# A transformer layer: attention, gated recurrence, convolved MLP, gated embedding, normalisation

A Trainium2 kernel in raw Bass, and a series of changes to it. Each change is traced through the code, then its result is given.

The layer's weights stream as units through three slots of `raw`: the sync queue loads them, the Scalar engine rounds each into `w_hi`, the Vector engine puts the remainder into `w_lo`, and the Tensor engine sums three products per block. The semaphores `raw_full`, `whi_ready`, `wlo_ready` and `unit_done` pass each slot round that circle. The opening transposes the rows of `x`, sums their squares into `stat` and runs throwaway matmuls in `keep_warm`. Among the weight units the engines place the rounds of the recurrent mixer and then 48 softmax steps, whose probabilities the Pool engine scales. The MLP's up projection runs partly in hardware loops with counts offset by the trip number, and every hand-over between engines is a counted semaphore.

## The inputs

The reference program's inputs, by name, type and shape:

~~~text
x: float32 [1, 512, 1024]
p: float32 [1, 1, 512, 256]
rel_bias: float32 [12, 32]
norm_mix: float32 [1, 1024]
w_in: float32 [1, 1024, 3840]
w_out: float32 [1, 1024, 1024]
lower_bounds: float32 [1, 512]
hgrn_gnorm: float32 [1, 64]
norm_ffn: float32 [1, 1024]
w_up: float32 [1, 1024, 5632]
conv_w: float32 [1, 3, 5632]
conv_b: float32 [1, 5632]
w_down: float32 [1, 2816, 1024]
norm_ple: float32 [1, 1024]
w_pe: float32 [1, 256, 1024]
w_pg: float32 [1, 1024, 1024]
norm_final: float32 [1024]
~~~

## The kernel

This version passes the check below. Parts that the changes do not touch are left out, as marked.

~~~python
from contextlib import ExitStack
import numpy as np
import concourse.bass as bass
from concourse import mybir
ALU = mybir.AluOpType
ACT = mybir.ActivationFunctionType
F32 = mybir.dt.float32
F32R = mybir.dt.float32r
I32 = mybir.dt.int32
P = 128
SEQ = 512
D = 1024
KT = D // P
TT = SEQ // P
HEAD = 64
FF = 2816
FT = FF // P
PLE = 256
EPS = 1e-6
N_BUCKETS = 32
MAX_DISTANCE = 2048
HEADS = 12
PAIRS = HEADS // 2
B_HEADS = 4
LEVELS = 9
MASKED_LEVELS = 6
HALF_LEVEL = 7
TABLE = SEQ + P
LOG_FLOOR = float(np.log(1e-30))
SCALE = HEAD ** -0.5
NEG_BIG = -1e30
A_Q, A_K, A_V, B_Q, B_Z, B_I, B_G, C_Q, C_K, C_V = 0, 3, 6, 9, 13, 17, 19, 21, 24, 27
UNITS = []
GROUPS = []
def _unit(matrix, k0, nk, c0, nc=P):
    UNITS.append((matrix, k0, nk, c0, nc))
def _group(kind, index):
    GROUPS.append((kind, index, len(UNITS) - 1))
# ... lines 39 to 54 left out
PROJ = len(UNITS)
# ... lines 56 to 58 left out
UP = len(UNITS)
# ... lines 60 to 64 left out
DOWN = len(UNITS)
# ... lines 66 to 69 left out
PE_UNITS = len(UNITS)
for _c in range(2):
    _unit("w_pe", 0, PLE // P, _c * 512, 512)
PG = len(UNITS)
# ... lines 74 to 76 left out
N_UNITS = len(UNITS)
UP_PEELED, UP_ROUND = 8, 6
UP_PAIRS = UP_ROUND // 2
UP_ROUNDS = (2 * FT - UP_PEELED) // UP_ROUND
assert UP_PEELED + UP_ROUNDS * UP_ROUND == 2 * FT
RAW = 3
SPLIT = 3
TURN_LAG, VALUE_LAG = 4, 5
PROBS = 5
V_UNITS = [g[2] for g in GROUPS if g[0] == "v"]
ROUND_SLOT, ROUND_SLOTS = 9, 9
ROUNDS = 2 * (LEVELS + 1)
def rounds_in(slot):
    return [n for n in range(ROUNDS) if ROUND_SLOT + n * ROUND_SLOTS // ROUNDS == slot]
def fills_of(n):
    return [n] if n // 2 < LEVELS else [2 * n - 2 * LEVELS, 2 * n - 2 * LEVELS + 1]
def kept_after(fill):
    return fill + 1 + min(max(fill - 2 * HALF_LEVEL + 1, 0), 2)
FILLS = 2 * LEVELS + 4
B_OUT_SLOT = ROUND_SLOT + ROUND_SLOTS
STEPS = HEADS * TT
TICKS = STEPS + TURN_LAG
TICK_SLOTS = range(B_OUT_SLOT + 1, B_OUT_SLOT + 1 + TICKS // TT)
def tick_places(slot):
    return {PROJ - 1: (4, 5, 6, 7), PROJ: (1, 3, 4, 6), PROJ + 1: (0, 1, 2, 3)}.get(slot, (1, 3, 5, 7))
LAST_VALUES = 4
def values_place(slot):
    return 2
def ticks_in(slot):
    return [TT * TICK_SLOTS.index(slot) + i for i in range(TT)] if slot in TICK_SLOTS else []
def ticks_before_values(slot):
    here = sum(k <= values_place(slot) for k in tick_places(slot)) if slot in TICK_SLOTS else 0
    return TT * sum(s < slot for s in TICK_SLOTS) + here
def split_late(slot):
    return TICK_SLOTS[0] < slot < PROJ - 1
def tile_of(n):
    return TT - 1 - n % TT
# ... lines 114 to 119 left out
def shape_constants():
    square = np.concatenate([np.eye(P), np.ones((P, P)), np.kron(np.eye(2), np.ones((HEAD, HEAD))), np.eye(P)[::-1]], 1)
    onehot = np.zeros((N_BUCKETS, TABLE))
    extra = np.full((HEADS, TABLE), NEG_BIG)
# ... lines 124 to 136 left out
    return {
        "c_square": square.astype(np.float32),
        "c_onehot": onehot.astype(np.float32),
        "c_extra": extra.astype(np.float32),
        "c_masks": np.concatenate(masks, 1).astype(np.int32),
    }
def build(nc, a, out):
    bias_dram = nc.dram_tensor("bias_table", [HEADS, TABLE], F32, kind="Internal").ap()
    with ExitStack() as ctx:
        def sb(name, shape, dt=F32, stack=ctx):
            return stack.enter_context(nc.sbuf_tensor(name, shape, dt))
        def sem(name):
            return ctx.enter_context(nc.semaphore(name))
# ... lines 150 to 153 left out
        w_hi = sb("w_hi", [P, SPLIT, 1024], F32R)
        w_lo = sb("w_lo", [P, SPLIT, 1024], F32R)
        square = sb("square", [P, 4 * P])
        ident, ones, half_ones, flip = (square[:, i * P:(i + 1) * P] for i in range(4))
        vec_cols = sb("vec_cols", [P, 4 * KT + 1])
        conv_cols = sb("conv_cols", [P, 4, 2 * FT])
# ... lines 160 to 166 left out
        mixing = ExitStack()
        q_both = sb("q_both", [P, 3, 2, SEQ], F32R, mixing)
        k_both = sb("k_both", [P, 3, 2, SEQ], F32R, mixing)
        k_lo = sb("k_lo", [P, 3, SEQ], F32R, mixing)
# ... lines 171 to 200 left out
        conv_rows = sb("conv_rows", [2 * FT, 4, P], F32, setup)
        rel_t = sb("rel_t", [N_BUCKETS, HEADS], F32, setup)
        onehot = sb("onehot", [N_BUCKETS, TABLE], F32, setup)
        extra = sb("extra", [HEADS, TABLE], F32, setup)
        table = sb("table", [HEADS, TABLE], F32, setup)
        setup.close()
        conv_g = sb("conv_g", [P, 3, SEQ])
        conv_v = sb("conv_v", [P, 3, SEQ])
        p_hi = sb("p_hi", [P, 2, SEQ], F32R)
        p_lo = sb("p_lo", [P, 2, SEQ], F32R)
        mlp = ExitStack()
        act_hi = sb("act_hi", [P, FT, SEQ], F32R, mlp)
        act_lo = sb("act_lo", [P, FT, SEQ], F32R, mlp)
        mlp.close()
        pe_out = sb("pe_out", [P, KT, SEQ])
        y_rows = sb("y_rows", [P, TT, D])
        gain_row = sb("gain_row", [P, D])
        p_rows = conv_g[:, 0:2, :].rearrange("p a n -> p (a n)").rearrange("p (t c) -> p t c", t=TT)
        banks = [ctx.enter_context(nc.psum_tensor(f"bank{i}", [P, 512], F32)) for i in range(8)]
        acc, score, turned, outs = banks[0:2], banks[2:4], banks[4:6], banks[6:8]
        PE_BANK = (2, 3, 6, 7)
        HALF_BANKS = ((banks[3], banks[7]), (banks[4], banks[5]))
        raw_full = [sem(f"raw_full{i}") for i in range(RAW)]
        blank_ready = sem("blank_ready")
        whi_ready, wlo_ready, unit_done = sem("whi_ready"), sem("wlo_ready"), sem("unit_done")
        acc_taken = sem("acc_taken")
        ident_in, square_in, masks_in, vec_in, conv_in, table_in = (
            sem(s) for s in ("ident_in", "square_in", "masks_in", "vec_in", "conv_in", "table_in"))
        x_in = [sem(f"x_in{t}") for t in range(TT)]
        filled = sem("filled")
        vec_turned, vec_ready, conv_turned, conv_ready = (
            sem(s) for s in ("vec_turned", "vec_ready", "conv_turned", "conv_ready"))
        x_kept_dve, x_kept_act = sem("x_kept_dve"), sem("x_kept_act")
        table_sum, table_ready, table_out = sem("table_sum"), sem("table_ready"), sem("table_out")
        x_turned, x_ready, sq_ready, sumsq_ready = (sem(s) for s in ("x_turned", "x_ready", "sq_ready", "sumsq_ready"))
        h_hi_ready, h_lo_ready = sem("h_hi_ready"), sem("h_lo_ready")
        rows_squared, newton, diag_ready, row_spread, r_ready = (
            sem(s) for s in ("rows_squared", "newton", "diag_ready", "row_spread", "r_ready"))
        squares_summed, root_chain, root_ready = sem("squares_summed"), sem("root_chain"), sem("root_ready")
        v_turned, v_ready = sem("v_turned"), sem("v_ready")
        z_chain, kin_arg, log_f, g_ready, kin_ready = (sem(s) for s in ("z_chain", "kin_arg", "log_f", "g_ready", "kin_ready"))
        f_ready, tot_ready, corner_zero = sem("f_ready"), sem("tot_ready"), sem("corner_zero")
        gate_ready, bq_ready = sem("gate_ready"), sem("bq_ready")
        qk_ready, b_spread = sem("qk_ready"), sem("b_spread")
        b_scored, b_kept, b_out, b_squared = (sem(s) for s in ("b_scored", "b_kept", "b_out", "b_squared"))
        b_summed, b_var, b_ln, b_rstd, b_newton = (sem(s) for s in ("b_summed", "b_var", "b_ln", "b_rstd", "b_newton"))
        b_normed, b_gated, b_hi_ready, b_mixed = (sem(s) for s in ("b_normed", "b_gated", "b_hi_ready", "b_mixed"))
# ... lines 248 to 264 left out
        GROUP_OF = {g[2]: i for i, g in enumerate(GROUPS)}
        GROUP_AT = {(g[0], g[1]): i for i, g in enumerate(GROUPS)}
# ... lines 267 to 272 left out
        def tot_at(level):
            return 1024 - (2048 >> level)
        def tot_of(level, pair, to):
            t = b_f if level == 0 else b_tot
            first = pair * 1024 + (0 if level == 0 else tot_at(level))
            return bass.AP(tensor=t[:, 0, :].tensor, offset=t[:, 0, :].offset + first + to[0], ap=[[2048, P], *to[1]])
        def kq_of(pair, to):
            return bass.AP(tensor=b_kq[:, 0, 0, :].tensor, offset=b_kq[:, 0, 0, :].offset + pair * 1024, ap=[[4096, P], *to])
        ATT_AT = {(b, b): b for b in range(TT)}
        ATT_AT.update({(0, 1): 4, (2, 3): 5, (0, 2): 6, (0, 3): 7, (1, 2): 8, (1, 3): 9})
        def values_before_tick(m):
            return sum(ticks_before_values(u + 1) <= m for u in V_UNITS)
        w_dram = {name: a[name][0] for name in ("w_in", "w_out", "w_up", "w_down", "w_pe", "w_pg")}
        @block.sync
        def _(sp):
            def load_unit(u, rnd=0):
                name, k0, nk, c0, ncol = UNITS[u]
                if u >= RAW:
                    sp.wait_ge(wlo_ready, rnd * UP_ROUND + (u - RAW + 1))
                src = w_dram[name][k0 * P:(k0 + nk) * P, bass.ds(rnd * (UP_PAIRS * P) + c0, ncol)]\
                    .rearrange("(k p) c -> p k c", p=P)
                dst = raw[:, u % RAW, 0:nk * ncol].rearrange("p (k c) -> p k c", c=ncol)
                sp.dma_start(dst, src).then_inc(raw_full[u % RAW], 16)
            sp.dma_start(square[:, 0:P], a["c_square"][:, 0:P]).then_inc(ident_in, 16)
            for t in range(TT):
                sp.dma_start(x_rows[:, t, :], a["x"][0, t * P:(t + 1) * P, :]).then_inc(x_in[t], 16)
            load_unit(0)
            load_unit(1)
            sp.dma_start(square[:, P:4 * P], a["c_square"][:, P:4 * P]).then_inc(square_in, 16)
            load_unit(2)
            sp.dma_start(conv_rows[:, 0:3, :], a["conv_w"][0].rearrange("t (b p) -> b t p", p=P)).then_inc(conv_in, 16)
            sp.dma_start(conv_rows[:, 3, :], a["conv_b"][0].rearrange("(b p) -> b p", p=P)).then_inc(conv_in, 16)
            sp.dma_start(rel_t[:, :], a["rel_bias"].rearrange("h b -> b h"), allow_slow_non_contiguous=True).then_inc(table_in, 16)
            sp.dma_start(onehot[:, :], a["c_onehot"]).then_inc(table_in, 16)
            sp.dma_start(extra[:, :], a["c_extra"]).then_inc(table_in, 16)
            sp.dma_start(masks[:, :], a["c_masks"]).then_inc(masks_in, 16)
            for u in range(3, UP + UP_PEELED):
                load_unit(u)
            with sp.Fori(0, UP_ROUNDS, 1) as rnd:
                for u in range(UP + UP_PEELED, UP + UP_PEELED + UP_ROUND):
                    load_unit(u, rnd)
            for u in range(DOWN, N_UNITS):
                load_unit(u)
                if u == DOWN + RAW:
                    sp.wait_ge(prod_ready, FT)
                    sp.dma_start(p_rows, a["p"][0, 0].rearrange("(t p) c -> p t c", p=P)).then_inc(p_in, 16)
                if u == PG + RAW:
                    sp.wait_ge(unit_done, PE_UNITS)
                    sp.dma_start(gain_row[:, :], a["norm_final"].rearrange("(o d) -> o d", o=1).to_broadcast([P, D]))\
                      .then_inc(gain_in, 16)
            for t, done, count in ((0, y_dve, 1), (1, y_act, 1), (2, y_dve, 2), (3, y_act, 2)):
                sp.wait_ge(done, count)
                sp.dma_start(out[0, t * P:(t + 1) * P, :], y_rows[:, t, :]).then_inc(stored, 16)
            sp.wait_ge(stored, 16 * TT)
        @block.tensor
        def _(pe):
            def products(bank, slot, k, nc_cols, c, x_hi, x_lo, first, last):
                at = k * nc_cols + c
                hi, lo = w_hi[:, slot, at:at + P], w_lo[:, slot, at:at + P]
                pe.matmul(bank, hi, x_hi, start=first, stop=False)
                pe.matmul(bank, hi, x_lo, start=False, stop=False)
                return pe.matmul(bank, lo, x_hi, start=False, stop=last)
            def wait_h(stage, k):
                pe.wait_ge(h_lo_ready, stage * KT + k + 1)
            def begin_unit(u, group, rnd=0):
                pe.wait_ge(wlo_ready, rnd * UP_ROUND + (u + 1))
                if group >= 2:
                    wait_taken(pe, group - 2, rnd)
            def sum_squares(stage):
                pe.wait_ge(sumsq_ready, KT * stage)
                pe.matmul(turned[0][:, :], ones, sumsq[:, :], start=True, stop=True).then_inc(squares_summed, 1)
            def spread_row():
                pe.wait_ge(diag_ready, 1)
                pe.matmul(turned[1][:, :], ones, scratch[:, 0, :], start=True, stop=True).then_inc(row_spread, 1)
            def b_round(n):
                level, pair = n // 2, n % 2
# ... lines 349 to 358 left out
                if level <= MASKED_LEVELS:
                    for c in range(2 * TT):
                        for half in range(2):
                            at = (2 * c + half) * HEAD
                            mm = pe.matmul(bank[half * HEAD:(half + 1) * HEAD, c * HEAD:(c + 1) * HEAD],
                                           keys[:, at:at + HEAD], queries[:, at:at + HEAD], start=True, stop=True)
                elif level == HALF_LEVEL:
                    for b in range(TT):
                        for hh in range(2):
                            at = hh * SEQ + b * P
                            mm = pe.matmul(bank[hh * HEAD:(hh + 1) * HEAD, b * HEAD:(b + 1) * HEAD],
                                           keys[:, at:at + HEAD], queries[:, at + HEAD:at + P], start=True, stop=True)
                elif level == HALF_LEVEL + 1:
                    for c in range(TT):
                        at = 2 * c * P
                        mm = pe.matmul(bank[:, c * P:(c + 1) * P], keys[:, at:at + P], queries[:, at + P:at + 2 * P],
                                       start=True, stop=True)
                else:
                    for hh, fill in enumerate(fills):
                        at = hh * SEQ
                        for jb in range(2):
                            mm = pe.matmul(score[fill % 2][:, 2 * jb * P:2 * (jb + 1) * P],
                                           keys[:, at + jb * P:at + (jb + 1) * P], queries[:, at + 2 * P:at + 4 * P],
                                           start=True, stop=True)
                        if hh == 0:
                            mm.then_inc(b_scored, 1)
                mm.then_inc(b_scored, 1)
            def b_values(pair):
                pe.wait_ge(b_kept, kept_after(FILLS - 1))
                pe.wait_ge(b_spread, 4)
                pe.wait_ge(corner_zero, 1)
                pe.wait_ge(v_ready, pair + 1)
                for ib in range(TT):
# ... lines 392 to 398 left out
            def b_norm_sum(pair):
                pe.wait_ge(b_squared, pair + 1)
                pe.wait_ge(v_ready, sum(u + 1 <= B_OUT_SLOT for u in V_UNITS))
                pe.matmul(turned[1 - pair][:, :], half_ones, b_f[:, pair, SEQ:2 * SEQ], start=True, stop=True)\
                  .then_inc(b_summed, 1)
            def turn_values(unit):
                g = V_UNITS.index(unit)
                wait_taken(pe, GROUP_OF[unit])
                steps_turned = ticks_before_values(unit + 1) - TURN_LAG
                if steps_turned > 0:
                    pe.wait_ge(probs_t_ready, min(steps_turned, STEPS))
                if g:
                    pe.wait_ge(v_ready, g)
                for t in range(TT):
                    mm = pe.transpose(turned[0][:, t * P:(t + 1) * P], v_t[:, t * P:(t + 1) * P], ident)
                mm.then_inc(v_turned, 1)
            def step_score(n):
# ... lines 416 to 423 left out
                rows = slice(hh * HEAD, (hh + 1) * HEAD)
                pe.matmul(score[n % 2][:, 0:keys], q_both[:, pair % 3, hh, queries], k_both[:, pair % 3, hh, 0:keys],
                          start=True, stop=False)
                pe.matmul(score[n % 2][:, 0:keys], q_both[rows, pair % 3, hh, queries], k_lo[rows, pair % 3, 0:keys],
                          start=False, stop=True).then_inc(scored, 1)
            def step_turn(n):
                pe.wait_ge(normed, n + 1)
# ... lines 431 to 439 left out
            def step_values(n):
                head, i = n // TT, tile_of(n)
                pair, rows = head // 2, slice((head % 2) * HEAD, (head % 2 + 1) * HEAD)
                pe.wait_ge(probs_t_ready, n + 1)
                if n % (2 * TT) == 0:
                    pe.wait_ge(v_ready, 2 + pair + 1)
                    if pair < 2:
                        pe.wait_ge(b_normed, pair + 1)
                    else:
                        pe.wait_ge(mix_ready, pair - 1)
                for jb in range(i + 1):
                    mm = pe.matmul(outs[pair % 2][rows, i * P:(i + 1) * P], v_tok[:, pair % 3, jb, rows],
                                   probs_t[:, n % 4, jb * P:(jb + 1) * P], start=(jb == 0), stop=(jb == i))
                mm.then_inc(weighted, 1)
# ... lines 454 to 457 left out
                    step_values(m - VALUE_LAG)
                if m < STEPS:
                    step_score(m)
            def mixers(slot, k):
                for at, n in zip((1, 4, 6), rounds_in(slot)):
                    if k == at:
                        b_round(n)
                if slot == B_OUT_SLOT:
                    if k == 1:
                        b_values(0)
                    if k == 4:
                        b_values(1)
                if slot == B_OUT_SLOT + 1 and k == 2:
                    b_norm_sum(0)
                if slot == B_OUT_SLOT + 1 and k == 4:
                    b_norm_sum(1)
                for at, m in zip(tick_places(slot), ticks_in(slot)):
                    if k == at:
                        tick(m)
                if slot == TICK_SLOTS[-1] and k == LAST_VALUES:
                    step_values(STEPS - 1)
                if slot - 1 in V_UNITS and k == values_place(slot):
                    turn_values(slot - 1)
            def keep_warm(count):
                for _ in range(count):
                    pe.matmul(banks[5][:, :], q_both[:, 0, 1, 0:P], q_both[:, 0, 0, :], start=True, stop=True)
            pe.wait_ge(blank_ready, 1)
            keep_warm(7)
            pe.wait_ge(ident_in, 16)
            for t in range(TT):
                pe.wait_ge(x_in[t], 16)
                if t >= 2:
                    pe.wait_ge(x_kept_dve, t - 1)
                    pe.wait_ge(x_kept_act, t - 1)
                for f in range(KT):
                    bank = banks[(2, 3, 6, 7)[t % 2 * 2 + f // 4]]
                    mm = pe.transpose(bank[:, f % 4 * P:(f % 4 + 1) * P], x_rows[:, t, f * P:(f + 1) * P], ident)
                    if f % 4 == 3:
                        mm.then_inc(x_turned, 1)
                keep_warm((5, 3, 2, 8)[t])
                if t == 2:
                    pe.wait_ge(vec_in, 16 * 5)
                    pe.transpose(banks[4][:, 0:4 * KT + 1], vec_rows[:, :], ident[0:4 * KT + 1, 0:4 * KT + 1])\
                      .then_inc(vec_turned, 1)
            def turn_conv():
                pe.wait_ge(conv_in, 16 * 2)
                pe.wait_ge(vec_ready, 1)
                for c in range(4):
                    mm = pe.transpose(banks[4][:, c * 2 * FT:(c + 1) * 2 * FT], conv_rows[:, c, :], ident[0:2 * FT, 0:2 * FT])
                mm.then_inc(conv_turned, 1)
            def look_up_bias():
                pe.wait_ge(table_in, 16 * 3)
                pe.matmul(outs[0][0:HEADS, :], rel_t[:, :], onehot[:, 0:512], start=True, stop=True)
                pe.matmul(outs[1][0:HEADS, 0:TABLE - 512], rel_t[:, :], onehot[:, 512:TABLE], start=True, stop=True)\
                  .then_inc(table_sum, 1)
            for u in range(PROJ):
                begin_unit(u, GROUP_OF[u])
                for k in range(KT):
                    if u == 0:
                        wait_h(0, k)
                    if u == 1 and k == 5:
                        pe.wait_ge(square_in, 16)
                        spread_row()
# ... lines 521 to 533 left out
            for u in range(PROJ, UP):
# ... lines 535 to 544 left out
                if u == PROJ + 1:
                    pe.wait_ge(mix_ready, PAIRS)
                    for v in (PROJ, PROJ + 1):
                        products(acc[v % 2][:, :], v % SPLIT, KT - 1, P, 0, *mixed(KT - 1), False, True).then_inc(unit_done, 1)
                if not early:
                    mm.then_inc(unit_done, 1)
# ... lines 551 to 584 left out
            for u in range(PE_UNITS, PG):
# ... lines 586 to 588 left out
                for c in range(4):
# ... lines 590 to 592 left out
                    for k in range(2):
                        mm = products(banks[PE_BANK[f % 4]][:, :], u % SPLIT, k, 512, c * P, p_hi[:, k, :], p_lo[:, k, :], k == 0, k == 1)
                    mm.then_inc(unit_done if c == 3 else pe_done, 1)
                if u == PE_UNITS:
                    sum_squares(2)
            def turn_result(f):
# ... lines 599 to 601 left out
                for t in range(TT):
                    mm = pe.transpose(banks[(2, 3, 6)[f % 3]][:, t * P:(t + 1) * P], x_t[:, f, t * P:(t + 1) * P], ident)
                mm.then_inc(y_turned, 1)
            for f in range(KT - 1):
# ... lines 606 to 637 left out
        def _(act):
# ... lines 639 to 644 left out
            def split_hi(u, rnd=0):
                _, _, nk, _, ncol = UNITS[u]
                act.wait_ge(raw_full[u % RAW], rnd * (16 * UP_ROUND // RAW) + 16 * (u // RAW + 1))
                if u >= SPLIT:
                    act.wait_ge(unit_done, rnd * UP_ROUND + (u - SPLIT + 1))
                act.activation(w_hi[:, u % SPLIT, 0:nk * ncol], raw[:, u % RAW, 0:nk * ncol], ACT.Copy)\
                   .then_inc(whi_ready, 1)
            def gain_x(stage, f):
                act.activation(h_hi[:, f, :], x_t[:, f, :], ACT.Copy, scale=vec_cols[:, stage * KT + f:stage * KT + f + 1])\
                   .then_inc(h_hi_ready, 1)
# ... lines 655 to 664 left out
            def spread():
                act.wait_ge(row_spread, 1)
                act.activation(r_row[:, :], turned[1][:, :], ACT.Copy).then_inc(r_ready, 1)
# ... lines 668 to 718 left out
            def split_piece(slot, n):
# ... lines 720 to 727 left out
                if kind == "q":
                    act.activation(q_both[own, i % 3, n, :], scratch[own, 0, :], ACT.Copy).then_inc(q_hi_ready, 1)
                else:
                    act.activation(k_both[own, i % 3, n, :], scratch[own, 1, :], ACT.Copy).then_inc(k_hi_ready, 1)
            def key_of(h):
                act.wait_ge(kin_arg, h + 1)
                part = b_kin[:, h // 2, (h % 2) * SEQ:(h % 2 + 1) * SEQ]
                act.activation(part, part, ACT.Exp, scale=-1.0).then_inc(kin_ready, 1)
            def forget_of(h):
                act.wait_ge(g_ready, h + 1)
                part = b_f[:, h // 2, (h % 2) * SEQ:(h % 2 + 1) * SEQ]
                act.activation(part, part, ACT.Exp).then_inc(f_ready, 1)
# ... lines 740 to 746 left out
            def b_square(pair):
                act.wait_ge(b_out, pair + 1)
                act.activation(b_f[:, pair, SEQ:2 * SEQ], outs[pair][:, :], ACT.Square).then_inc(b_squared, 1)
# ... lines 750 to 764 left out
            def square_result(f):
                act.wait_ge(y_kept, f + 1)
                square_block(f, banks[(2, 3, 6)[f % 3]], range(TT))
            def load_bias(pair):
                act.dma_start(bias[:, pair % 2, :, :], bias_of(pair)).then_inc(bias_in[pair % 2], 16)
# ... lines 770 to 780 left out
            def bias_of(pair):
                return bass.AP(tensor=bias_dram.tensor, offset=2 * pair * TABLE, ap=[[1, P], [TABLE, 2], [1, SEQ]])
            def mixers(slot):
# ... lines 784 to 793 left out
                    b_square(1)
                for i, m in enumerate(ticks_in(slot)):
                    if m % (2 * TT) == 0 and 2 * TT <= m < (PAIRS - 1) * 2 * TT:
                        act.wait_ge(logits, m)
                        load_bias(m // (2 * TT) + 1)
                    if 0 <= m - TURN_LAG < STEPS:
                        step_keep(m - TURN_LAG)
                    if m < STEPS:
                        step_exp(m)
                    if slot == B_OUT_SLOT + 1 and i in (1, 2):
                        b_rstd_of(i - 1)
                    if slot < PROJ - 1:
                        split_piece(slot, i)
                if ROUND_SLOT <= slot < PROJ - 1:
                    for n in range(len(rounds_in(slot) or ticks_in(slot)), 2):
                        split_piece(slot, n)
            def square_rows(t):
                act.wait_ge(x_in[t], 16)
                if t:
                    act.wait_ge(rows_squared, t)
                act.activation(scratch[:, 2:4, :].rearrange("p a n -> p (a n)"), x_rows[:, t, :], ACT.Square,
                               accum_out=stat[:, 0, t:t + 1]).then_inc(rows_squared, 1)
            for t in range(TT):
                if t == 0:
                    square_rows(0)
                if t == 3:
                    act.wait_ge(vec_turned, 1)
                    act.activation(vec_cols[:, :], banks[4][:, 0:4 * KT + 1], ACT.Copy, scale=-0.5).then_inc(vec_ready, 1)
                    split_hi(0)
                act.wait_ge(x_turned, 2 * t + 2)
                act.activation(x_t[:, 4:8, t * P:(t + 1) * P],
                               banks[(3, 7)[t % 2]][:, :].rearrange("p (f c) -> p f c", f=4), ACT.Copy).then_inc(x_kept_act, 1)
            act.wait_ge(x_kept_act, TT)
            act.wait_ge(x_kept_dve, TT)
            act.wait_ge(vec_ready, 1)
            for f in range(KT):
                gain_x(0, f)
            split_hi(1)
            for t in range(1, TT):
                square_rows(t)
            act.wait_ge(filled, 1)
            def beside_unit(u):
                beside = u == PROJ + 1
                kind = GROUPS[GROUP_OF[u - 1]][0] if u - 1 in GROUP_OF else None
                if beside:
                    mixers(u)
                if kind == "x":
                    take(GROUP_OF[u - 1])
                if u == UP + 1:
                    root(1)
                    act.preload_act_table(ACT.Silu)
                if u == PROJ - 1:
                    for n in range(2):
                        split_piece(u, n)
                if u + 2 < N_UNITS:
                    split_hi(u + 2)
                if u == PE_UNITS:
                    act.preload_act_table_set("natural_log_exp_and_others")
                if u == 1:
                    spread()
                if u == PE_UNITS + 1:
                    root(2)
                    act.preload_act_table(ACT.Sigmoid)
                if 2 <= u < 2 + B_HEADS:
                    key_of(u - 2)
                    forget_of(u - 2)
                if kind not in (None, "x"):
                    take(GROUP_OF[u - 1])
                if u == ROUND_SLOT + 1:
                    act.preload_act_table_set("natural_log_exp_and_others")
                if u == 3:
                    act.wait_ge(conv_turned, 1)
                    act.activation(conv_cols[:, :, :], banks[4][:, 0:8 * FT].rearrange("p (c b) -> p c b", c=4),
                                   ACT.Copy).then_inc(conv_ready, 1)
                if u == 6:
                    act.wait_ge(table_ready, 2)
                    act.dma_start(bias_dram, table[:, :]).then_inc(table_out, 16)
                if u <= PROJ and not beside:
                    mixers(u)
                if u == DOWN + 10:
                    act.wait_ge(p_turned, 1)
                    for c in range(2):
                        act.activation(p_hi[:, c, :], turned[c][:, :], ACT.Copy).then_inc(p_hi_ready, 1)
                if PE_UNITS <= u < PG:
                    for c in range(4):
                        f = 4 * (u - PE_UNITS) + c
                        if c < 3:
                            act.wait_ge(pe_done, 3 * (u - PE_UNITS) + c + 1)
                        else:
                            act.wait_ge(unit_done, u + 1)
                        act.activation(pe_out[:, f, :], banks[PE_BANK[f % 4]][:, :], ACT.Copy).then_inc(pe_kept, 1)
                if PG + 1 < u < N_UNITS - 1:
                    square_result(u - 2 - PG)
# ... lines 887 to 898 left out
            def square_half(h):
                act.wait_ge(half_turned, 2 * h + 2)
                square_block(KT - 1, HALF_BANKS[h][1], (2 * h, 2 * h + 1))
            def guess_half(h):
                v, guess = stat[:, 1, 2 * h:2 * h + 2], stat[:, 2, 2 * h:2 * h + 2]
                act.wait_ge(mean_ready, h + 1)
                act.activation(guess, v, ACT.Ln).then_inc(y_ln, 1)
                act.wait_ge(y_ln, h + 1)
                act.activation(guess, guess, ACT.Exp, scale=-0.5).then_inc(y_guess, 1)
            def scale_half(h):
                t = 2 * h + 1
                act.wait_ge(half_kept, h + 1)
                act.wait_ge(y_rstd, 3 * (h + 1))
                act.activation(y_rows[:, t, :], y_rows[:, t, :], ACT.Copy, scale=stat[:, 0, t:t + 1]).then_inc(y_act, 1)
            sigmoid_half(0)
            square_result(KT - 3)
            square_result(KT - 2)
            square_half(0)
            sigmoid_half(1)
            act.preload_act_table_set("natural_log_exp_and_others")
            guess_half(0)
            scale_half(0)
            square_half(1)
            guess_half(1)
            scale_half(1)
        @block.vector
        def _(dve):
            dve.memset(q_both[:, 0, :, :].bitcast(F32), 0.0).then_inc(blank_ready, 1)
            def split_lo(u, rnd=0):
                _, _, nk, _, ncol = UNITS[u]
                dve.wait_ge(whi_ready, rnd * UP_ROUND + (u + 1))
                dve.tensor_tensor(w_lo[:, u % SPLIT, 0:nk * ncol], raw[:, u % RAW, 0:nk * ncol],
                                  w_hi[:, u % SPLIT, 0:nk * ncol].bitcast(F32), ALU.subtract).then_inc(wlo_ready, 1)
            def lo_x(stage, f):
                dve.wait_ge(h_hi_ready, stage * KT + f + 1)
                dve.scalar_tensor_tensor(out=h_lo[:, f, :], in0=x_t[:, f, :], scalar=vec_cols[:, stage * KT + f:stage * KT + f + 1],
                                         in1=h_hi[:, f, :].bitcast(F32), op0=ALU.mult, op1=ALU.subtract).then_inc(h_lo_ready, 1)
            def rstd_of_rows():
                dve.wait_ge(rows_squared, TT)
                v, y, t = stat[:, 1, :], stat[:, 2, :], stat[:, 3, :]
                n = [0]
                def link(ins):
                    n[0] += 1
                    ins.then_inc(newton, 1)
                    dve.wait_ge(newton, n[0])
                link(dve.tensor_scalar(v, stat[:, 0, :], 1.0 / D, EPS, ALU.mult, ALU.add))
                link(dve.tensor_scalar(stat_bits[:, 0, :], v.bitcast(I32), 1, None, ALU.logical_shift_right))
                link(dve.tensor_scalar(stat_bits[:, 1, :], stat_bits[:, 0, :], -1.0, float(0x5F3759DF), ALU.mult, ALU.add))
                guess = stat_bits[:, 1, :].bitcast(F32)
                for step in range(3):
                    y0 = guess if step == 0 else y
# ... lines 950 to 971 left out
            def times_r(out, bank):
                return dve.tensor_tensor(out, bank, r_row[:, :], ALU.mult)
# ... lines 974 to 1040 left out
            def split_piece(slot, hh):
                kind, i, _ = GROUPS[GROUP_OF[slot - 1]]
                own, other = (slice(h * HEAD, (h + 1) * HEAD) for h in (hh, 1 - hh))
                if kind == "q" and 0 <= hh < 2:
                    dve.wait_ge(q_hi_ready, 2 * i + hh + 1)
                    dve.tensor_tensor(q_both[other, i % 3, hh, :], scratch[own, 0, :],
                                      q_both[own, i % 3, hh, :].bitcast(F32), ALU.subtract).then_inc(q_ready, 1)
                elif kind == "k" and 0 <= hh < 2:
                    dve.wait_ge(k_hi_ready, 2 * i + hh + 1)
# ... lines 1050 to 1059 left out
            def keep_result(f):
                dve.wait_ge(y_turned, f + 1)
                cols = slice(f * P, (f + 1) * P)
                dve.tensor_tensor(y_rows[:, :, cols], banks[(2, 3, 6)[f % 3]][:, :].rearrange("p (t c) -> p t c", t=TT),
                                  gain_row[:, cols].rearrange("p (o c) -> p o c", o=1).to_broadcast([P, TT, P]), ALU.mult)\
                   .then_inc(y_kept, 1)
            def split_act(j, rnd=0):
                count, value = rnd * UP_PAIRS + (j + 1), conv_v[:, j % 3, :]
                hi, lo = (t[:, bass.ds(rnd * UP_PAIRS + j, 1), :].rearrange("p o n -> p (o n)") for t in (act_hi, act_lo))
                dve.wait_ge(prod_ready, count)
                dve.tensor_copy(hi, value).then_inc(act_hi_ready, 1)
                dve.wait_ge(act_hi_ready, count)
                dve.tensor_tensor(lo, value, hi.bitcast(F32), ALU.subtract).then_inc(act_ready, 1)
            def decayed(n):
# ... lines 1074 to 1078 left out
                else:
                    if level >= 3:
                        dve.wait_ge(tot_ready, level - 2)
                    s = 1 << (level - 2)
                    if level < LEVELS:
                        both = kq_of(pair, [[2048 + s, 2], [2 * s, 512 // s], [1, s]])
                        total = tot_of(level - 2, pair, (1, [[-1, 2], [2, 512 // s], [0, s]]))
# ... lines 1086 to 1157 left out
            def step_invert(n):
                dve.wait_ge(exped, n + 1)
                dve.reciprocal(row_inv[:, n:n + 1], row_sum[:, n:n + 1]).then_inc(inverted, 1)
# ... lines 1161 to 1198 left out
            for t in range(TT):
                dve.wait_ge(x_turned, 2 * t + 1)
                dve.tensor_copy(x_t[:, 0:4, t * P:(t + 1) * P], banks[(2, 6)[t % 2]][:, :].rearrange("p (f c) -> p f c", f=4))\
                   .then_inc(x_kept_dve, 1)
            split_lo(0)
# ... lines 1204 to 1208 left out
            rstd_of_rows()
            dve.wait_ge(ident_in, 16)
            diagonal()
            def finish_table():
# ... lines 1213 to 1218 left out
            def beside_unit(u):
                beside = u == PROJ + 1
                kind = GROUPS[GROUP_OF[u - 1]][0] if u - 1 in GROUP_OF else None
                if beside:
                    mixers(u)
                if u == UP + 1:
                    root_step(1)
                if u - 1 in GROUP_OF:
                    take(GROUP_OF[u - 1])
                if u == PROJ - 1:
                    for hh in range(2):
                        split_piece(u, hh)
                if u + 2 < N_UNITS and not split_late(u):
                    split_lo(u + 2)
                if kind:
                    use(GROUP_OF[u - 1])
                if u == 4:
                    finish_table()
                if UP + 2 < u <= DOWN + 1 and (u - UP) % 2 == 1:
                    split_act((u - UP) // 2 - 1)
                if u <= PROJ and not beside:
                    mixers(u)
                if u == DOWN + 10:
                    for c in range(2):
                        dve.wait_ge(p_hi_ready, c + 1)
                        dve.tensor_tensor(p_lo[:, c, :], turned[c][:, :], p_hi[:, c, :].bitcast(F32), ALU.subtract).then_inc(p_ready, 1)
                if u == PE_UNITS + 1:
                    root_step(2)
                if u > PG:
                    add_gated(u - 1 - PG)
                    if u > PG + 1:
                        if u == PG + 2:
                            dve.wait_ge(gain_in, 16)
                        keep_result(u - 2 - PG)
# ... lines 1253 to 1297 left out
            def scale_half(h):
                dve.wait_ge(half_kept, h + 1)
                dve.wait_ge(y_rstd, 3 * (h + 1))
                dve.tensor_scalar(y_rows[:, 2 * h, :], y_rows[:, 2 * h, :], stat[:, 0, 2 * h:2 * h + 1], None, ALU.mult)\
                   .then_inc(y_dve, 1)
# ... lines 1303 to 1310 left out
            scale_half(0)
            keep_half(1)
            mean_half(1)
            root_half(1)
            scale_half(1)
        @block.gpsimd
        def _(pool):
            pool.memset(eps_col[:, :], EPS).then_inc(filled, 1)
            pool.wait_ge(filled, 1)
            def add_squares(stage, f):
                pool.wait_ge(sq_ready, (KT - 1) * stage + f)
                pool.wait_ge(sumsq_ready, KT * stage + f)
                pool.tensor_tensor(sumsq[:, :], sumsq[:, :], scratch[:, 2 + f % 2, :], ALU.add).then_inc(sumsq_ready, 1)
            for level in range(1, LEVELS - 1):
                size = 1024 >> level
                parts_of = b_f[:, :, :] if level == 1 else b_tot[:, :, tot_at(level - 1):tot_at(level - 1) + 2 * size]
                both = parts_of.rearrange("p a (b t) -> p a b t", t=2)
                if level == 1:
                    pool.wait_ge(f_ready, B_HEADS)
                else:
                    pool.wait_ge(tot_ready, level - 1)
                pool.tensor_tensor(b_tot[:, :, tot_at(level):tot_at(level) + size], both[:, :, :, 0], both[:, :, :, 1], ALU.mult)\
                    .then_inc(tot_ready, 1)
            pool.wait_ge(tot_ready, LEVELS - 2)
            pool.wait_ge(table_out, 16)
            pool.memset(b_att[HEAD:P, :, 0:TT * P].rearrange("p h (b i) -> p h b i", b=TT)[:, :, :, 0:HEAD], 0.0)\
                .then_inc(corner_zero, 1)
            pool.wait_ge(corner_zero, 1)
            for n in range(STEPS):
                keys = (tile_of(n) + 1) * P
                pool.wait_ge(inverted, n + 1)
                pool.tensor_scalar(probs[:, n % PROBS, 0:keys], probs[:, n % PROBS, 0:keys], row_inv[:, n:n + 1], None, ALU.mult)\
                    .then_inc(normed, 1)
            for f in range(1, KT):
                add_squares(0, f)
            def multiply(j, rnd=0):
                pool.wait_ge(silu_ready, rnd * UP_PAIRS + (j + 1))
                pool.wait_ge(tap0_ready, rnd * UP_ROUND + (2 * j + 2))
                pool.tensor_tensor(conv_v[:, j % 3, :], conv_g[:, j % 3, :], conv_v[:, j % 3, :], ALU.mult).then_inc(prod_ready, 1)
            for j in range(UP_PEELED // 2):
                multiply(j)
            with pool.Fori(0, UP_ROUNDS, 1) as rnd:
                for j in range(UP_PEELED // 2, UP_PEELED // 2 + UP_PAIRS):
                    multiply(j, rnd)
            for f in range(1, KT):
                add_squares(1, f)
_INS = ["x", "p", "rel_bias", "norm_mix", "w_in", "w_out", "hgrn_gnorm", "norm_ffn", "w_up", "conv_w", "conv_b",
        "w_down", "norm_ple", "w_pe", "w_pg", "norm_final"]
def kernel(**inputs):
    import concourse.bacc as _bacc
    from concourse.bass_utils import run_bass_kernel_spmd as _run
# ... lines 1362 to 1364 left out
    aps = {name[3:]: nc.dram_tensor(name, v.shape, mybir.dt.from_np(v.dtype), kind="ExternalInput").ap()
           for name, v in arrays.items()}
    out = nc.dram_tensor("out", (1, SEQ, D), F32, kind="ExternalOutput").ap()
# ... lines 1368 to 1370 left out
~~~

## The check

Each version is built for the chip and then run in the instruction-level simulator with its race detector on. The run must end, and the outputs must be finite and agree with the reference within bounds. A version can fail by a data race (a PSUM bank conflict among them), a semaphore race, a deadlock, NaN or inf, wrong values, a read of memory that it has not written, or a refusal by the build. The simulator fills memory that was never written with NaN and refuses most reads of bytes that still belong to an earlier tile.

## Change 1, to the kernel above

~~~diff
--- before.py
+++ after.py
@@ -221,7 +221,6 @@
         PE_BANK = (2, 3, 6, 7)
         HALF_BANKS = ((banks[3], banks[7]), (banks[4], banks[5]))
         raw_full = [sem(f"raw_full{i}") for i in range(RAW)]
-        blank_ready = sem("blank_ready")
         whi_ready, wlo_ready, unit_done = sem("whi_ready"), sem("wlo_ready"), sem("unit_done")
         acc_taken = sem("acc_taken")
         ident_in, square_in, masks_in, vec_in, conv_in, table_in = (
@@ -478,11 +477,6 @@
                     step_values(STEPS - 1)
                 if slot - 1 in V_UNITS and k == values_place(slot):
                     turn_values(slot - 1)
-            def keep_warm(count):
-                for _ in range(count):
-                    pe.matmul(banks[5][:, :], q_both[:, 0, 1, 0:P], q_both[:, 0, 0, :], start=True, stop=True)
-            pe.wait_ge(blank_ready, 1)
-            keep_warm(7)
             pe.wait_ge(ident_in, 16)
             for t in range(TT):
                 pe.wait_ge(x_in[t], 16)
@@ -494,7 +488,6 @@
                     mm = pe.transpose(bank[:, f % 4 * P:(f % 4 + 1) * P], x_rows[:, t, f * P:(f + 1) * P], ident)
                     if f % 4 == 3:
                         mm.then_inc(x_turned, 1)
-                keep_warm((5, 3, 2, 8)[t])
                 if t == 2:
                     pe.wait_ge(vec_in, 16 * 5)
                     pe.transpose(banks[4][:, 0:4 * KT + 1], vec_rows[:, :], ident[0:4 * KT + 1, 0:4 * KT + 1])\
@@ -814,9 +807,9 @@
                 act.activation(scratch[:, 2:4, :].rearrange("p a n -> p (a n)"), x_rows[:, t, :], ACT.Square,
                                accum_out=stat[:, 0, t:t + 1]).then_inc(rows_squared, 1)
             for t in range(TT):
-                if t == 0:
-                    square_rows(0)
-                if t == 3:
+                if t < 3:
+                    square_rows(t)
+                else:
                     act.wait_ge(vec_turned, 1)
                     act.activation(vec_cols[:, :], banks[4][:, 0:4 * KT + 1], ACT.Copy, scale=-0.5).then_inc(vec_ready, 1)
                     split_hi(0)
@@ -828,9 +821,8 @@
             act.wait_ge(vec_ready, 1)
             for f in range(KT):
                 gain_x(0, f)
+            square_rows(3)
             split_hi(1)
-            for t in range(1, TT):
-                square_rows(t)
             act.wait_ge(filled, 1)
             def beside_unit(u):
                 beside = u == PROJ + 1
@@ -923,7 +915,6 @@
             scale_half(1)
         @block.vector
         def _(dve):
-            dve.memset(q_both[:, 0, :, :].bitcast(F32), 0.0).then_inc(blank_ready, 1)
             def split_lo(u, rnd=0):
                 _, _, nk, _, ncol = UNITS[u]
                 dve.wait_ge(whi_ready, rnd * UP_ROUND + (u + 1))
~~~

The change deletes `keep_warm`, its `blank_ready` semaphore and the opening memset of `q_both`, and spreads the `square_rows` calls differently over the Scalar engine's start. Two things are to be checked: whether every element of `q_both` that `step_score` reads is written without that memset, and whether `rows_squared` reaches `TT` only when all four columns of `stat[:, 0, :]` hold their sums.

For head `hh` of pair `i`, the Scalar engine writes `q_both[own, i % 3, n, :]`, the 64 partitions of that head, and the Vector engine writes `q_both[other, i % 3, hh, :]`, the other 64. Both cover all 512 columns, for both values of the head index. `step_score` reads `q_both[:, pair % 3, hh, queries]`, which lies inside those two halves, so no zero of the memset survives to a score. The printed readers of the zeros were the `keep_warm` matmuls, and they go together with the `blank_ready` wait.

The loop `for t in range(TT)` now calls `square_rows(t)` for t = 0, 1, 2, and `square_rows(3)` stands after the eight `gain_x` calls. Each call adds one to `rows_squared`, and each with t > 0 first waits for count t. Four calls give four increments, one per column in order, so `dve.wait_ge(rows_squared, TT)` sees 4 only after column 3. The Scalar queue reaches the last call through `x_kept_dve` at 4, which the Vector copies raise ahead of `rstd_of_rows`, so no circle closes.

Verdict: it passes the check.

Result: the version passed the check.

## Change 2, on top of change 1

~~~diff
--- before.py
+++ after.py
@@ -292,9 +292,10 @@
                     .rearrange("(k p) c -> p k c", p=P)
                 dst = raw[:, u % RAW, 0:nk * ncol].rearrange("p (k c) -> p k c", c=ncol)
                 sp.dma_start(dst, src).then_inc(raw_full[u % RAW], 16)
-            sp.dma_start(square[:, 0:P], a["c_square"][:, 0:P]).then_inc(ident_in, 16)
             for t in range(TT):
                 sp.dma_start(x_rows[:, t, :], a["x"][0, t * P:(t + 1) * P, :]).then_inc(x_in[t], 16)
+                if t == 0:
+                    sp.dma_start(square[:, 0:P], a["c_square"][:, 0:P]).then_inc(ident_in, 16)
             load_unit(0)
             load_unit(1)
             sp.dma_start(square[:, P:4 * P], a["c_square"][:, P:4 * P]).then_inc(square_in, 16)
@@ -1326,7 +1327,6 @@
             pool.wait_ge(table_out, 16)
             pool.memset(b_att[HEAD:P, :, 0:TT * P].rearrange("p h (b i) -> p h b i", b=TT)[:, :, :, 0:HEAD], 0.0)\
                 .then_inc(corner_zero, 1)
-            pool.wait_ge(corner_zero, 1)
             for n in range(STEPS):
                 keys = (tile_of(n) + 1) * P
                 pool.wait_ge(inverted, n + 1)
~~~

The change issues the load of `square[:, 0:P]` after the first load of `x_rows`, and drops the Pool queue's wait on `corner_zero` after the memset of `b_att`. Two things are to be checked: whether every reader of `ident` is ordered behind `ident_in`, and whether each access that must follow the memset of `b_att` is ordered behind it without the Pool queue's own wait.

`ident` is columns 0 to 127 of `square`, and only their load raises `ident_in`, by 16. On the Tensor queue `pe.wait_ge(ident_in, 16)` stands ahead of the opening transposes, and those of `turn_conv`, `turn_values` and `turn_result` come later on that queue. The Vector queue has `dve.wait_ge(ident_in, 16)` ahead of `diagonal()`. The waits name the load itself, so its place behind one load of `x_rows` does not matter, and no wait precedes either load on `sp`.

The memset clears blocks of `b_att` in partitions 64 to 127 and raises `corner_zero` to 1. `b_values` holds its own `pe.wait_ge(corner_zero, 1)`. The next Pool instruction scales `probs` behind `pool.wait_ge(inverted, n + 1)` with n = 0. That count comes from `step_invert(0)`, which waits for `exped` at 1, the exponentials of the scores of `step_score(0)`. Ticks begin in slot 19, and `b_values(0)` runs in slot 18 of the same Tensor queue. The scale therefore starts behind `corner_zero` at 1, with the memset finished.

Verdict: it passes the check.

Result: the version passed the check.

## Change 3, on top of change 2

~~~diff
--- before.py
+++ after.py
@@ -1323,7 +1323,6 @@
                     pool.wait_ge(tot_ready, level - 1)
                 pool.tensor_tensor(b_tot[:, :, tot_at(level):tot_at(level) + size], both[:, :, :, 0], both[:, :, :, 1], ALU.mult)\
                     .then_inc(tot_ready, 1)
-            pool.wait_ge(tot_ready, LEVELS - 2)
             pool.wait_ge(table_out, 16)
             pool.memset(b_att[HEAD:P, :, 0:TT * P].rearrange("p h (b i) -> p h b i", b=TT)[:, :, :, 0:HEAD], 0.0)\
                 .then_inc(corner_zero, 1)
~~~

The change removes the Pool queue's wait for `tot_ready` at `LEVELS - 2`, which stood between the products into `b_tot` and the memset of `b_att`. Two things are to be checked: whether the memset of `b_att` touches no bytes that the last product reads or writes, and whether every reader of the last level of `b_tot` waits for its `tot_ready` count itself.

Level 7 is the last of the seven products. Its size is 8; it reads columns 992 to 1007 of `b_tot` and writes 1008 to 1015. The memset writes `b_att`, another tensor, so the two name no common bytes.

The printed reader in `decayed` waits for `tot_ready` at `level - 2`, which is 7 for level 9. The readers keep their own order.

What remains is the Pool engine itself. The product covers 128 partitions, the memset `HEAD:P`, 64 to 127. The Trainium skill, "GPSIMD Engine Reference", says that each of the eight cores serves its own sixteen partitions of an instruction and starts the next one while other cores may still be writing. The race detector counts the sixteens from an instruction's first partition: core 4 has 64 to 79 in the product and core 0 has them in the memset. The product itself waited for `tot_ready` at 6, and the memset now waits only for `table_out` at 16, raised by a store that follows `table_ready`. Neither shows the seventh product finished, so core 0 may write partitions 64 to 79 while core 4 still writes there, which the race detector rejects even where the bytes differ.

Verdict: it fails with a data race.

Result: the version failed with a data race.

~~~text
RaceCondition: Serialization hazard (Pool instruction with Q7 core 4 writing SBUF partitions 64-79 then Pool instruction with Q7 core 0 writing SBUF partitions 64-79): the earlier instruction is Pool instruction #13 and engine Pool is only synchronized with Pool instructions through #12 when the current instruction issues; two Q7 cores both reading, or both writing, the same 16 SBUF partitions at the same time can corrupt data and hang the Pool engine (seen on trn2 hardware). Make the Pool engine wait for the earlier instruction's completion before it issues the current one.
Earlier instruction:
[cut]
~~~

## Change 4, to the kernel above

~~~diff
--- before.py
+++ after.py
@@ -923,7 +923,7 @@
             scale_half(1)
         @block.vector
         def _(dve):
-            dve.memset(q_both[:, 0, :, :].bitcast(F32), 0.0).then_inc(blank_ready, 1)
+            dve.memset(w_lo[:, 2, 0:P + 512].bitcast(F32), 0.0).then_inc(blank_ready, 1)
             def split_lo(u, rnd=0):
                 _, _, nk, _, ncol = UNITS[u]
                 dve.wait_ge(whi_ready, rnd * UP_ROUND + (u + 1))
~~~

The change points the Vector engine's opening memset at the first `P + 512` columns of `w_lo` slot 2 instead of at `q_both[:, 0, :, :]`. Two things are to be checked: whether the memset of `w_lo` is ordered before the write of that slot by `split_lo(2)`, and whether everything `keep_warm` reads has been written when `blank_ready` lets it start.

The memset of `w_lo[:, 2, 0:P + 512]` raises `blank_ready` to 1. The Tensor queue waits for that before anything else, and then its transposes raise `x_turned` to 8. The Scalar queue waits for 8 at t = 3 and only afterwards issues `split_hi(2)`, whose count `split_lo(2)` needs as `whi_ready` at 3. The slot's later write therefore comes behind the memset.

`keep_warm` still multiplies `q_both[:, 0, 1, 0:P]` by `q_both[:, 0, 0, :]`. Slot 0 of `q_both` is next written in `split_piece`, which the Scalar queue reaches behind that same wait for `x_turned` at 8. The Tensor queue raises `x_turned` only after `keep_warm(7)`. So when `blank_ready` opens the queue, its first matmul reads columns of `q_both` that have never been written.

A chip would only multiply leftover bytes into `banks[5]`, which `spread_row` overwrites with `start=True` before `spread` reads it. The simulator refuses the read.

Verdict: it reads memory that it has not written, or goes out of bounds.

Result: the version read memory that it had not written, or went out of bounds.

~~~text
RuntimeError: Attempt to read data for sbuf tensor q_both (id: 22) accessed memory that's uninitialized
~~~
